# A change to a kernel

A Trainium2 kernel in Tile for eight cores. Each change is traced through the code before it is run; then its result is given, and at the end why.

## The inputs

From the reference program:

~~~python
D_MODEL = 2048
BATCH = 1
SEQ = 256
DEPTH = 2
CHUNK = 64
N_MIXERS = 4
HEAD_DIM = 128
MIX_HEADS = D_MODEL // HEAD_DIM
DIFF_QK_DIM = HEAD_DIM // 2
Q_BLOCK = 128
N_BUCKETS = 32
BUCKET_MAX_DIST = 128
GMLP_WIDTH = D_MODEL
GMLP_BLOCK = 128
GMLP_GROUPS = MIX_HEADS
SWA_WINDOW = 128
SWA_WINDOW_CHUNKS = SWA_WINDOW // CHUNK
SWA_KV_HEADS = MIX_HEADS // 4
SSM_WIDTH = D_MODEL // 2
SSM_GROUP = 16
SSM_GROUPS = SSM_WIDTH // SSM_GROUP
SSM_STATE = 64
MEM_LEN = 256
MEM_HEADS = 4
MEM_WIDTH = MEM_HEADS * HEAD_DIM
FFN_HIDDEN = ((8 * D_MODEL // 3 + 255) // 256) * 256
A_PROJ = 2 * MIX_HEADS * 2 * DIFF_QK_DIM + MIX_HEADS * HEAD_DIM
A_OUT = MIX_HEADS * HEAD_DIM
B_PROJ = 2 * GMLP_WIDTH
B_OUT = GMLP_WIDTH
C_PROJ = (MIX_HEADS + 2 * SWA_KV_HEADS) * HEAD_DIM
C_OUT = MIX_HEADS * HEAD_DIM
D_PROJ = SSM_WIDTH
D_OUT = SSM_WIDTH
EPS = 1e-6
kernel_name = 'hybrid_chunk_causal_trunk'
~~~

The reference program's inputs, by name, type and shape, before any split over the cores:

~~~text
x: bfloat16 [1, 256, 2048]
mem: bfloat16 [1, 256, 2048]
rel_bias: bfloat16 [32, 16]
norm_mix_g: bfloat16 [2, 2048]
norm_mem_g: bfloat16 [2, 2048]
norm_ffn_g: bfloat16 [2, 2048]
mem_w_kv: bfloat16 [2, 2048, 1024]
mem_q_norm_g: bfloat16 [2, 128]
mem_k_norm_g: bfloat16 [2, 128]
ffn_w_gate: bfloat16 [2, 2048, 5632]
ffn_w_up: bfloat16 [2, 2048, 5632]
ffn_w_down: bfloat16 [2, 5632, 2048]
a_w_in: bfloat16 [1, 2048, 6656]
a_w_out: bfloat16 [1, 2560, 2048]
a_q_norm_g: bfloat16 [1, 64]
a_k_norm_g: bfloat16 [1, 64]
a_lambda_q1: bfloat16 [1, 64]
a_lambda_k1: bfloat16 [1, 64]
a_lambda_q2: bfloat16 [1, 64]
a_lambda_k2: bfloat16 [1, 64]
a_subln_g: bfloat16 [1, 128]
b_w_in: bfloat16 [1, 2048, 4608]
b_w_out: bfloat16 [1, 2560, 2048]
b_ln_g: bfloat16 [1, 2048]
b_ln_b: bfloat16 [1, 2048]
b_w_s: bfloat16 [1, 16, 128, 128]
b_b_s: bfloat16 [1, 16, 128]
c_w_in: bfloat16 [0, 2048, 3584]
c_w_out: bfloat16 [0, 2560, 2048]
c_q_norm_g: bfloat16 [0, 128]
c_k_norm_g: bfloat16 [0, 128]
c_sinks: bfloat16 [0, 16]
d_w_in: bfloat16 [0, 2048, 1536]
d_w_out: bfloat16 [0, 1536, 2048]
d_lambda_re: bfloat16 [0, 64, 64]
d_lambda_im: bfloat16 [0, 64, 64]
d_log_dt: bfloat16 [0, 64]
d_B_re: bfloat16 [0, 64, 64, 16]
d_B_im: bfloat16 [0, 64, 64, 16]
d_C_re: bfloat16 [0, 64, 16, 64]
d_C_im: bfloat16 [0, 64, 16, 64]
d_D: bfloat16 [0, 64, 16]
d_glu_w: bfloat16 [0, 1024, 2048]
d_glu_b: bfloat16 [0, 2048]
~~~

## The kernel

This version passes the check below. Parts that the changes do not touch are left out, as marked.

~~~python
import numpy as np
import ml_dtypes
from contextlib import ExitStack
from concourse import mybir
import concourse.bass as bass
BF = mybir.dt.bfloat16
F32 = mybir.dt.float32
AF = mybir.ActivationFunctionType
ALU = mybir.AluOpType
AX = mybir.AxisListType
A8 = ("core_a", "core_b", "hbm")
EPS = 1e-6
T = 128
D = 2048
HID = 704
PAYO = 320
PAYX = 272
UNIT = 3072
RING = 11
NB4 = 13
def input_shard_spec():
    return {
# ... lines 23 to 35 left out
def _buckets():
    edges = [8, 12, 16, 23, 32, 46, 64, 91]
    res = []
    for rel in range(-255, 129):
        n = abs(rel)
        b = n if n < 8 else 7 + sum(n >= e for e in edges)
        res.append(b + (16 if rel > 0 else 0))
    return res
def kernel(tc, ins, outs):
    with ExitStack() as es:
        _body(tc, tc.nc, ins, outs, es)
def _body(tc, nc, ins, outs, es):
    G = [list(range(8))]
    pid = nc.partition_id()
    bf = ml_dtypes.bfloat16
    PE, ACT, DVE, POOL, SP = nc.tensor, nc.scalar, nc.vector, nc.gpsimd, nc.sync
# ... lines 52 to 63 left out
    big = es.enter_context(tc.sbuf_pool(name="big", bufs=NB4))
# ... lines 65 to 67 left out
    dp = es.enter_context(tc.tile_pool(name="dram", bufs=1, space=bass.MemoryType.DRAM))
    def mmt(name="mm"):
        return pm.tile([128, 512], F32, name=name, tag="mm")
    def tpt(name="tp"):
        return pt.tile([128, 512], F32, name=name, tag="tp")
    def tptb(name="tpb"):
        return pt.tile([128, 1024], BF, name=name, tag="tp")
    def b4(name, shape=(128, D), dt=BF):
        return big.tile(list(shape), dt, name=name, tag="b4")
    def rtile(name, shape=(128, 2, 128)):
        return resp.tile(list(shape), F32, name=name, tag="res")
    def at(shape, dt, name, **kw):
        return ap.tile(list(shape), dt, name=name, **kw)
    def ct(shape, dt, name):
        return cp.tile(list(shape), dt, name=name)
    o_all = [xp.tile([128, 8, PAYO], BF, name=f"oall{h}") for h in range(2)]
    x_all = [xp.tile([128, 8, PAYX], BF, name=f"xall{h}") for h in range(2)]
    rec = [[xp.tile([128, 8, 128], BF, name=f"rec{h}{j}") for j in range(2)] for h in range(2)]
    st_all = [xp.tile([128, 8, 2], F32, name=f"st{h}") for h in range(2)]
# ... lines 87 to 90 left out
    es.enter_context(tc.manual_schedule())
    def allgather(dst, src):
        s = sems.pop(0)
        inc = cc.remote_dma_broadcast_einops(dst, src, remote_sem=s, repeat="R p f -> S p R f")
        cc.wait_inc(s, inc, acquire=[dst])
    def alltoall(dst, src):
        s = sems.pop(0)
        inc = cc.remote_dma_broadcast_einops(dst, src, remote_sem=s, rearrange="R p S f -> S p R f")
        cc.wait_inc(s, inc, acquire=[dst])
# ... lines 100 to 102 left out
    def wdma(out, in_, limit=True, gate=None):
        i = SP.dma_start(out=out, in_=in_).ins
        n = flight["n"]
        if limit and len(hist) >= n:
            tc.add_manual_dep(i, hist[-n].name, sync_dep, reason="bound the weight queue")
        gate = gate or gate_next[0]
        if gate is not None:
            tc.add_manual_dep(i, gate.name, sync_dep, reason="let the exchange go first")
        hist.append(i)
        gate_next[0] = None
    gate_next = [None]
    def unit(name):
        return wp.tile([128, UNIT], BF, name=name, tag="ring", bufs=RING)
    def load_in(src, nblk, plan, name, limit):
        v = src[:, 0:nblk * 2048].rearrange("(k p) (s c) -> p k s c", p=128, s=nblk)
        tiles, used, where = {}, {}, {}
# ... lines 119 to 128 left out
        def get(k, s):
            t, o = where[k, s]
            return t[:, o:o + 256]
        yield get
    def load_x(src, nblk, t, limit):
        wdma(t[:], src[:, nblk * 2048:].rearrange("(k p) c -> p k c", p=128)[:, :, bass.ds((pid // 2) * 128, 128)], limit)
    def load_out(src, name, limit=True):
        r = []
        v = src.rearrange("(k p) c -> p k c", p=128)
        for q in range(2):
            t = unit(name)
            tv = t[:, 0:2560].rearrange("p (k c) -> p k c", c=256)
            wdma(tv, v[:, q * 10:q * 10 + 10, :], limit)
            r += [tv[:, k, :] for k in range(10)]
        return r
    def load_gu(l, grp, res):
        h0, h1 = ((0, 384), (384, 704))[grp]
        w = h1 - h0
        g = ins["ffn_w_gate"][l].rearrange("(k p) c -> p k c", p=128)
        u = ins["ffn_w_up"][l].rearrange("(k p) c -> p k c", p=128)
        in_b4 = l == 1 and grp == 1
        k = 0
        while k < 16:
            n = min(3 if in_b4 else 4, 16 - k)
            t = b4(f"gub{l}") if in_b4 else unit(f"gu{l}")
            tv = t[:, 0:n * 2 * w].rearrange("p (k c) -> p k c", c=2 * w)
            wdma(tv[:, :, 0:w], g[:, k:k + n, h0:h1])
            wdma(tv[:, :, w:2 * w], u[:, k:k + n, h0:h1])
            res += [tv[:, q, :] for q in range(n)]
            k += n
            yield
    def load_down(l, qs=range(6), gate=None):
        r = []
        s = ins["ffn_w_down"][l]
        for q in qs:
            t = b4(f"wd{l}_{q}")
            if q == 5:
                wdma(t[0:64, :], s[640:704, :], True, gate)
                wdma(t[64:128, :], s[576:640, :])
            else:
                wdma(t[:], s[q * 128:(q + 1) * 128, :], True, gate if q == qs[0] else None)
            r.append(t)
        return r
    xt, mt, wkv = [None, None], [None, None], [None, None]
    hT, hL, memT = [None] * 2, [None] * 2, [None] * 2
    wg, wl = [None] * 2, [None] * 2
    kshape = (128, 16, 128)
    xt[0] = b4("xt0")
    SP.dma_start(out=xt[0][:, 0:1024], in_=ins["x"][0, 0:128, 0:1024])
    cmat = ct([128, 256], BF, "cmat_sb")
    ACT.dma_start(out=cmat[:], in_=c_bf[:, :])
# ... lines 180 to 185 left out
    R_MEM, R_F, R_Q, R_K, R_SUB, R_MQ, R_MK, R_BS = 32, 0, 4, 5, 6, 7, 9, 11
# ... lines 187 to 192 left out
    def sm(out, in_):
        small.append((out, in_))
    for r, k in ((R_Q, "a_q_norm_g"), (R_K, "a_k_norm_g")):
        sm(rowsB[r:r + 1, :].rearrange("p (a b) -> p a b", a=2), ins[k][0:1, :].unsqueeze(1).to_broadcast([1, 2, 64]))
# ... lines 197 to 199 left out
    sm(rowsB[R_BS:R_BS + 2, :], ins["b_b_s"][0, :, :])
    sm(rowsB[R_F:R_F + 4, :], ins["norm_ffn_g"].rearrange("l (o p) -> (l o) p", p=128))
    sm(rb[:], ins["rel_bias"][:, :])
    sm(ohs[:], c_oh[:, :])
    for i, k in enumerate(("a_lambda_q1", "a_lambda_q2", "a_lambda_k1", "a_lambda_k2")):
        sm(lv[:, i, :], ins[k][0:1, :])
    def smalls(n):
        for _ in range(n):
            if small:
                o, i = small.pop(0)
                POOL.dma_start(out=o, in_=i)
    w0 = []
    for h in range(2):
        mt[h] = b4(f"mt{h}")
    wkv[0] = b4("wkv0", kshape)
    hT[0], hL[0] = b4("hT0", kshape), b4("hL0", kshape)
    memT[0], memT[1] = b4("memT0", kshape), b4("memT1", kshape)
    wg[0], wl[0] = b4("wg0", kshape), b4("wl0", kshape)
    wx0 = b4("wx0", kshape)
    xt[1] = b4("xt1")
    hT[1], hL[1] = b4("hT1", kshape), b4("hL1", kshape)
    wkv[1] = b4("wkv1", kshape)
    wg[1] = b4("wg1", kshape)
    def load_kv(l, gate=None):
        wdma(wkv[l][:], ins["mem_w_kv"][l].rearrange("(k p) c -> p k c", p=128), False, gate)
    smalls(14)
    x0b = []
    plan0 = [(0, 0, 0, 4), (0, 1, 0, 4), (0, 2, 0, 4), (1, 0, 4, 8), (1, 1, 4, 8), (1, 2, 4, 8),
             (2, 0, 8, 16), (3, 1, 8, 16), (2, 2, 8, 12), (3, 2, 12, 16)]
    for r in load_in(ins["a_w_in"][0], 3, plan0, "win0", False):
        if r == (0, 0) and not x0b:
            x0b.append(SP.dma_start(out=xt[0][:, 1024:2048], in_=ins["x"][0, 0:128, 1024:2048]))
        if r == (0, 2):
            SP.dma_start(out=xt[1][:], in_=ins["x"][0, 128:256, :])
        if r == (1, 2):
            SP.dma_start(out=mt[0][:], in_=ins["mem"][0, 0:128, :])
            SP.dma_start(out=mt[1][:], in_=ins["mem"][0, 128:256, :])
            load_kv(0)
        w0 = r
    load_x(ins["a_w_in"][0], 3, wx0, False)
    load_kv(1)
    epst = ct([128, 1], F32, "epst")
    DVE.memset(epst[:], EPS)
    mhalf = ct([128, 2], F32, "mhalf")
    DVE.memset(mhalf[:], -0.5)
    ones_b = ct([128, 128], BF, "ones_b")
    DVE.memset(ones_b[:], 1.0)
    ones_f = ct([128, 128], F32, "ones_f")
    DVE.memset(ones_f[:], 1.0)
    identf = ct([128, 128], F32, "identf")
    actb = [at([128, 6, 128], BF, f"actb{i}") for i in range(2)]
    for t in actb:
        POOL.memset(t[64:128, 5, :], 0.0)
    gvA = ct([128, 64], F32, "gvA")
    gm1 = ct([128, 2], F32, "gm1")
    gv = ct([128, 32], F32, "gv")
    gder = ct([128, 5], F32, "gder")
    def prep_a():
        DVE.tensor_copy(identf[:], ident)
        gp = tptb("gpa")
        PE.transpose(gp[:, 0:32], rowsA[:], ident[0:32, 0:32])
        DVE.tensor_copy(gvA[:, 0:32], gp[:, 0:32])
    def prep_m():
        gp = tptb("gpm")
        PE.transpose(gp[:, 0:32], rowsM[:], ident[0:32, 0:32])
        DVE.tensor_copy(gvA[:, 32:64], gp[:, 0:32])
    nlam = ct([128, 1], F32, "nlam")
    bias = [ct([128, 256], BF, f"bias{h}") for h in range(2)]
    bdr = dp.tile([2, 384], BF, name="bdr")
    bvec = at([2, 384], BF, "bvec", tag="m1", bufs=5)
    def prep_b():
        gp = tptb("gpb")
        PE.transpose(gp[:, 0:32], rowsB[:], ident[0:32, 0:32])
        bp = tpt("bp")
        PE.matmul(bp[0:2, 0:384], lhsT=rb[:], rhs=ohs[:], start=True, stop=True)
        DVE.tensor_copy(gv[:], gp[:, 0:32])
        ACT.activation(bvec[:], bp[0:2, 0:384], AF.Copy)
        DVE.tensor_copy(gm1[:], gvA[:, bass.ds(pid * 2 + 16, 2)])
        DVE.memset(gder[:], 0.0)
        DVE.tensor_scalar(gder[0:64, 0:1], gv[0:64, R_Q:R_Q + 1], 0.125, None, ALU.mult)
        DVE.tensor_scalar(gder[64:128, 1:2], gv[64:128, R_Q:R_Q + 1], 0.125, None, ALU.mult)
        DVE.tensor_scalar(gder[:, 2:3], gv[:, R_SUB:R_SUB + 1], 0.8, None, ALU.mult)
        DVE.tensor_scalar(gder[:, 3:5], gv[:, R_MQ:R_MQ + 2], 128.0 ** -0.5, None, ALU.mult)
    def prep_l():
        lprod = at([1, 2, 64], F32, "lprod", tag="m1", bufs=5)
        DVE.tensor_tensor(lprod[:], lv[:, 0:2, :], lv[:, 2:4, :], ALU.mult)
        lsum = at([1, 2], F32, "lsum")
        DVE.tensor_reduce(lsum[:], lprod[:], AX.X, ALU.add)
        lexp = at([1, 2], F32, "lexp")
        ACT.activation(lexp[:], lsum[:], AF.Exp)
        nlam1 = at([1, 1], F32, "nlam1")
        DVE.scalar_tensor_tensor(nlam1[:], lexp[:, 1:2], -0.2, lexp[:, 0:1], ALU.add, ALU.subtract)
        return nlam1
    def prep_c(nlam1):
        nlp = tpt("nlp")
        PE.matmul(nlp[:, 0:1], lhsT=ones_f[0:1, :], rhs=nlam1[:], start=True, stop=True)
        DVE.tensor_copy(nlam[:], nlp[:, 0:1])
    def bias_dma():
        SP.dma_start(out=bdr[:], in_=bvec[:])
        for h in range(2):
            src = bdr[h:h + 1, 0:256]
            SP.dma_start(out=bias[h][:], in_=bass.AP(src.tensor, src.offset, [[1, 128], [1, 256]]))
    def bias_mask():
        for h in range(2):
            POOL.memset(bias[h][64:128, 192:256], -1e30)
    def rstd_act(dst, src, scale):
        ACT.activation(dst, src, AF.Ln, scale=scale, bias=epst[:, 0:1])
        ACT.activation(dst, dst, AF.Exp, scale=-0.5)
    kvt, qzt = b4("kvt", (128, 4, 256), F32), b4("qzt", (128, 2, 2, 2, 128), F32)
    kT = [kvt[:, h, :].rearrange("p (a t) -> p a t", a=2) for h in range(2)]
    vv = [kvt[:, 2 + h, :] for h in range(2)]
    qz = [qzt[:, h] for h in range(2)]
    qx = [ct([128, 128], F32, f"qx{h}") for h in range(2)]
    qsel = ct([128, 128], F32, "qsel")
    toff = (pid % 2) * 64
    def eps_sel(dst, ss, mul, add):
        val = at([128, 1], F32, "epv", bufs=2)
        POOL.tensor_scalar(val[:], ss, mul, add, ALU.mult, ALU.add)
        POOL.tensor_scalar(dst, identf[:, bass.ds(toff, 64)], val[:, 0:1], None, ALU.mult)
    def tok_rstd(src, junk, sel=None):
        ss = at([128, 1], F32, "ss", bufs=2)
        ACT.activation(junk, src, AF.Square, accum_out=ss[:])
        if sel is not None:
            eps_sel(sel, ss[:], 128.0 * EPS / D, 128.0 * EPS * EPS)
        rs = at([128, 1], F32, "rs0", bufs=4)
        rstd_act(rs[:], ss[:], 1.0 / D)
        return rs
    rsx, rsm = [None, None], [None, None]
    def x_trans(h):
        tps = []
        for g in range(2):
            ps = tptb("xtp")
            for k in range(8):
                PE.transpose(ps[:, k * 128:(k + 1) * 128], xt[h][:, (g * 8 + k) * 128:(g * 8 + k + 1) * 128], ident)
            tps.append(ps)
        pieces = []
        def sub(q):
            xg, sl_ = pieces[q]
            (DVE, POOL)[h].tensor_tensor(hL[h][:, sl_, :], xg[:], hT[h][:, sl_, :], ALU.subtract)
        for q in range(4):
            g, o = q // 2, (q % 2) * 512
            xg = at([128, 4, 128], F32, "xgt", tag="t2", bufs=4)
            sl_ = slice(q * 4, q * 4 + 4)
            DVE.tensor_tensor(xg[:], tps[g][:, o:o + 512].rearrange("p (k t) -> p k t", t=128),
                              gvA[:, sl_].unsqueeze(2).to_broadcast([128, 4, 128]), ALU.mult)
            ACT.activation(hT[h][:, sl_, :], xg[:], AF.Copy)
            pieces.append((xg, sl_))
            if q > 0:
                sub(q - 1)
        sub(3)
    def x_sq(h):
        rsx[h] = tok_rstd(xt[h][:], wg[1][:].rearrange("p k t -> p (k t)"), qsel[:, h * 64:h * 64 + 64])
    ps_q, ps_v = [None, None], []
    def in_mm(h, ks, extra=()):
        if ps_q[h] is None:
            ps_q[h] = mmt("qk")
            ps_v.append(mmt("vx"))
        pv = ps_v[h][:, 0:256]
        for src, lo in ((hT, 0), (hL, 1)):
            for s in range(3 - lo):
                for k in ks:
                    if s < 2:
                        PE.matmul(ps_q[h][:, s * 256:s * 256 + 256], lhsT=src[h][:, k, :], rhs=w0(k, s),
                                  start=k == 0 and lo == 0 and s == 0, stop=k == 15 and lo == 1 and s == 1)
                    else:
                        PE.matmul(pv, lhsT=src[h][:, k, :], rhs=w0(k, 2), start=k == 0, stop=k == 15)
                    if extra:
                        extra.pop(0)()
        while extra:
            extra.pop(0)()
    ps_xq = []
    def in_mmx(h):
        if h == 0:
            ps_xq.append(mmt("xq"))
        def one(src, k):
            PE.matmul(ps_xq[0][:, h * 64:h * 64 + 64], lhsT=wx0[:, k, :], rhs=src[h][:, k, bass.ds(toff, 64)],
                      start=src is hT and k == 0, stop=src is hL and k == 15)
        return [lambda src=src, k=k: one(src, k) for src in (hT, hL) for k in range(16)]
    def in_norm(h):
        rs = rsx[h]
        ps1 = ps_q[h]
        sq = at([128, 512], F32, "sqq", tag="ft", bufs=3)
        ss = at([128, 8], F32, "ss9", bufs=2)
        ACT.activation(sq[:], ps1[:], AF.Square, scale=rs[:, 0:1])
        DVE.tensor_reduce(ss[:], sq[:].rearrange("p (g d) -> p g d", d=64), AX.X, ALU.add)
        yield
        r8 = at([128, 8], F32, "r9", bufs=2)
        rstd_act(r8[:], ss[:], 1.0 / 64)
        yield
        DVE.tensor_scalar(r8[:], r8[:], rs[:, 0:1], None, ALU.mult)
        qn = at([128, 512], F32, "qn", tag="ft", bufs=3)
        DVE.tensor_tensor(qn[:].rearrange("p (g d) -> p g d", d=64),
                          ps1[:].rearrange("p (g d) -> p g d", d=64),
                          r8[:].unsqueeze(2).to_broadcast([128, 8, 64]), ALU.mult)
        yield qn
    def v_copy(h):
        ACT.activation(vv[h], ps_v[h][:, 0:256], AF.Copy, scale=rsx[h][:, 0:1])
    def in_qt(h, qn):
        tp = tpt("qkt")
        for b in range(4):
            PE.transpose(tp[:, b * 128:(b + 1) * 128], qn[:, b * 128:(b + 1) * 128], identf[:])
        ACT.activation(kvt[:, h, :], tp[:, 256:512], AF.Copy, scale=gv[:, R_K:R_K + 1])
        for i in range(2):
            DVE.tensor_scalar(qz[h][:, :, i, :], tp[:, 0:256].rearrange("p (a t) -> p a t", t=128),
                              gder[:, i:i + 1], None, ALU.mult)
    def q_norm(l, h, px, n, dst):
        DVE.tensor_scalar(qx[h][:, 0:n], px[:, 0:n], gder[:, 3 + l:4 + l], None, ALU.mult)
        sq = at([128, 128], BF, "qsq", bufs=2)
        ACT.activation(sq[:, 0:n], px[:, 0:n], AF.Square)
        def fin():
            PE.matmul(dst, lhsT=qsel[:, 0:n], rhs=ones_f[:, 0:1], start=True, stop=False)
            PE.matmul(dst, lhsT=sq[:, 0:n], rhs=ones_b[:, 0:1], start=False, stop=True)
            r = at([128, 1], F32, "qr", bufs=2)
            DVE.tensor_scalar(r[0:n], dst, 1.0 / 128, None, ALU.mult)
            POOL.tensor_tensor(r[0:n], r[0:n], mhalf[0:n, 0:1], ALU.pow)
            return r
        return fin
    def mem_sq(h):
        rsm[h] = tok_rstd(mt[h][:], (wg, wl)[h][0][:].rearrange("p k t -> p (k t)"))
    def mem_trans(h):
        for g in range(2):
            ps = tptb("mtp")
            for k in range(8):
                PE.transpose(ps[:, k * 128:(k + 1) * 128], mt[h][:, (g * 8 + k) * 128:(g * 8 + k + 1) * 128], ident)
            dst = memT[h][:, g * 8:(g + 1) * 8, :].rearrange("p k t -> p (k t)")
            DVE.tensor_copy(dst, ps[:])
    def mem_w(l, engs, qs=range(4)):
        c = R_MEM + 16 * l
        late = {}
        for q in qs:
            sl_ = slice(q * 4, q * 4 + 4)
            eng = engs[q % len(engs)]
            gain = gvA[:, c + q * 4:c + q * 4 + 4].unsqueeze(2).to_broadcast([128, 4, 128])
            if l == 1:
                eng.tensor_tensor(wg[l][:, sl_, :], wkv[l][:, sl_, :], gain, ALU.mult)
                continue
            wf = at([128, 4, 128], F32, "wf", tag="ft", bufs=3)
            eng.tensor_tensor(wf[:], wkv[l][:, sl_, :], gain, ALU.mult)
            ACT.activation(wg[l][:, sl_, :], wf[:], AF.Copy)
            if eng in late:
                late.pop(eng)()
            late[eng] = lambda eng=eng, sl_=sl_, wf=wf: eng.tensor_tensor(wl[l][:, sl_, :], wf[:], wg[l][:, sl_, :], ALU.subtract)
        for f in late.values():
            f()
    kv_dst = {0: [[x_all[0][:, :, 0:128], x_all[1][:, :, 0:128]], [x_all[0][:, :, 128:256], x_all[1][:, :, 128:256]]],
              1: [[o_all[0][:, :, h * 128:h * 128 + 128]] for h in range(2)]}
    ps_kv = [None, None]
    def mem_mm(l, lo=(0, 1), ks=range(16)):
        if ps_kv[l] is None:
            ps_kv[l] = mmt("kvp")
        for w in lo:
            for k in ks:
                for h in range(2):
                    PE.matmul(ps_kv[l][:, h * 128:(h + 1) * 128], lhsT=memT[h][:, k, :], rhs=(wg, wl)[w][l][:, k, :],
                              start=w == 0 and k == 0 and h == 0, stop=w == 1 - l and k == 15 and h == 1)
    def mem_send(l):
        ph = at([128, 256], BF, "kvh", bufs=2)
        if l == 1:
            for h in range(2):
                DVE.tensor_scalar(ph[:, h * 128:(h + 1) * 128], ps_kv[l][:, h * 128:(h + 1) * 128], rsm[h][:, 0:1], None, ALU.mult)
            allgather(o_all[0][:, :, 0:256], ph[:])
            return
        pf = at([128, 256], F32, "kvf", tag="m1", bufs=5)
        pl = at([128, 256], BF, "kvl")
        for h in range(2):
            DVE.tensor_scalar(pf[:, h * 128:(h + 1) * 128], ps_kv[l][:, h * 128:(h + 1) * 128], rsm[h][:, 0:1], None, ALU.mult)
        ACT.activation(ph[:], pf[:], AF.Copy)
        i = DVE.tensor_tensor(pl[:], pf[:], ph[:], ALU.subtract)
        allgather(x_all[0][:, :, 0:256], ph[:])
        allgather(x_all[1][:, :, 0:256], pl[:])
        return i.ins
    kmT = [ct([128, 256], F32, f"kmT{l}") for l in range(2)]
    vm = [ct([128, 256], (F32, BF)[l], f"vm{l}") for l in range(2)]
    def mem_post(l):
        ksl = at([128, 2, 128], F32, "ksl", tag="m1", bufs=5)
        sq = at([128, 256], F32, "sqm", tag="ft", bufs=3)
        ss = at([128, 2], F32, "ssm")
        vml = vm[l][:].rearrange("p (h d) -> p h d", h=2)
        sel = lambda h, j, off: kv_dst[l][h][j][:, bass.ds((pid // 2) + off, 1), :].rearrange("p o d -> p (o d)")
        for h in range(2):
            if l == 0:
                POOL.tensor_tensor(ksl[:, h, :], sel(h, 0, 0), sel(h, 1, 0), ALU.add)
            else:
                POOL.tensor_copy(ksl[:, h, :], sel(h, 0, 0))
        POOL.tensor_tensor(sq[:], ksl[:].rearrange("p h d -> p (h d)"), ksl[:].rearrange("p h d -> p (h d)"), ALU.mult)
        DVE.tensor_reduce(ss[:], sq[:].rearrange("p (h d) -> p h d", h=2), AX.X, ALU.add)
        if l == 0:
            rstd_act(ss[:], ss[:], 1.0 / 128)
        else:
            POOL.tensor_scalar(ss[:], ss[:], 1.0 / 128, EPS, ALU.mult, ALU.add)
            POOL.tensor_tensor(ss[:], ss[:], mhalf[:], ALU.pow)
        return ksl, ss
    def mem_kn(l, ksl, ss):
        vml = vm[l][:].rearrange("p (h d) -> p h d", h=2)
        sel = lambda h, j, off: kv_dst[l][h][j][:, bass.ds((pid // 2) + off, 1), :].rearrange("p o d -> p (o d)")
        for h in range(2):
            if l == 0:
                POOL.tensor_tensor(vml[:, h, :], sel(h, 0, 4), sel(h, 1, 4), ALU.add)
            else:
                POOL.tensor_copy(vml[:, h, :], sel(h, 0, 4))
        kn = at([128, 2, 128], F32, "kn", tag="m1", bufs=5)
        DVE.tensor_tensor(kn[:], ksl[:], ss[:].unsqueeze(2).to_broadcast([128, 2, 128]), ALU.mult)
        return kn
    def mem_kt(l, kn):
        tp = (mmt, tpt)[l]("kmt")
        for h in range(2):
            PE.transpose(tp[:, h * 128:(h + 1) * 128], kn[:, h, :], identf[:])
        DVE.tensor_scalar(kmT[l][:], tp[:, 0:256], gv[:, R_MK + l:R_MK + l + 1], None, ALU.mult)
    def cross_s(l, h, r, n=128):
        s = mmt("cs")
        PE.matmul(s[0:n, 0:256], lhsT=qx[h][:, 0:n], rhs=kmT[l][:], start=True, stop=True)
        nm = at([128, 1], F32, "cnm", bufs=2)
        DVE.tensor_reduce(nm[0:n], s[0:n, 0:256], AX.X, ALU.max, negate=True)
        DVE.tensor_tensor(nm[0:n], nm[0:n], r[0:n], ALU.mult)
        e = at([128, 256], F32, "ce", tag="m1", bufs=5)
        sm_ = at([128, 1], F32, "csm", bufs=2)
        ACT.activation(e[0:n], s[0:n, 0:256], AF.Exp, bias=nm[0:n, 0:1], scale=r[0:n, 0:1], accum_out=sm_[0:n])
        return e, sm_, n
    def cross_n(e, sm_, n, dt=F32):
        DVE.reciprocal(sm_[0:n], sm_[0:n])
        p = e if dt == F32 else at([128, 256], BF, "cpb", bufs=2)
        DVE.tensor_scalar(p[0:n], e[0:n], sm_[0:n, 0:1], None, ALU.mult)
        return p, dt, n
    def cross_t(e):
        e, dt, n = e
        tp = tpt("cpt") if dt == F32 else tptb("cptb")
        for b in range(2):
            PE.transpose(tp[:, b * n:(b + 1) * n], e[0:n, b * 128:(b + 1) * 128], (identf[:] if dt == F32 else ident)[0:n, 0:n])
        pT = at([128, 256], F32, "cpT", tag="m1", bufs=5) if dt == F32 else at([128, 256], BF, "cpTb", bufs=2)
        ACT.activation(pT[:, 0:2 * n], tp[:, 0:2 * n], AF.Copy)
        return pT, n
    def cross_o(l, pT, *pays):
        pT, n = pT
        o = mmt("co")
        for b in range(2):
            PE.matmul(o[:, 0:n], lhsT=vm[l][:, b * 128:(b + 1) * 128], rhs=pT[:, b * n:(b + 1) * n], start=(b == 0), stop=(b == 1))
        for i, pay in enumerate(pays):
            if l == 0:
                DVE.tensor_copy(pay[:, 256:320], o[:, i * 64:i * 64 + 64])
            else:
                ACT.activation(pay[:, 256:320], o[:, 0:64], AF.Copy)
    def attn_s(h, hd):
        nk = h + 1
        W = nk * 128
        s = mmt("as")
        sv = s[:, 0:2 * W].rearrange("p (i k) -> p i k", i=2)
        PE.matmul(sv, lhsT=jflip, rhs=bias[hd][:, 256 - W:256].unsqueeze(1).to_broadcast([128, 2, W]), start=True, stop=False)
        for i in range(2):
            for b in range(nk):
                PE.matmul(sv[:, i, b * 128:(b + 1) * 128], lhsT=qz[h][:, hd, i, :], rhs=kT[b][:, hd, :],
                          start=False, stop=(i == 1 and b == nk - 1))
        nm = at([128, 2], F32, "anm", bufs=2)
        sm_ = at([128, 2], F32, "asm", bufs=2)
        e = at([128, 2, 256], F32, "ae", tag="t2", bufs=4)
        DVE.tensor_reduce(nm[:], sv, AX.X, ALU.max, negate=True)
        for i in range(2):
            ACT.activation(e[:, i, 0:W], sv[:, i, :], AF.Exp, bias=nm[:, i:i + 1], accum_out=sm_[:, i:i + 1])
        return e, sm_
    def attn_c(h, hd, e, sm_):
        W = (h + 1) * 128
        DVE.reciprocal(sm_[:], sm_[:])
        DVE.tensor_scalar(e[:, 1, 0:W], e[:, 1, 0:W], sm_[:, 1:2], nlam[:, 0:1], ALU.mult, ALU.mult)
        DVE.scalar_tensor_tensor(e[:, 0, 0:W], e[:, 0, 0:W], sm_[:, 0:1], e[:, 1, 0:W], ALU.mult, ALU.add)
    def attn_t(h, hd, e, aT):
        W = (h + 1) * 128
        tp = tpt("atp")
        for b in range(h + 1):
            PE.transpose(tp[:, b * 128:(b + 1) * 128], e[:, 0, b * 128:(b + 1) * 128], identf[:])
        ACT.activation(aT[:, hd, 0:h + 1, :], tp[:, 0:W].rearrange("p (b t) -> p b t", t=128), AF.Copy)
    def attn_o(h, aT):
        o = mmt("ao")
        for hd in range(2):
            for b in range(h + 1):
                PE.matmul(o[:, hd * 128:(hd + 1) * 128], lhsT=vv[b][:, hd * 128:(hd + 1) * 128], rhs=aT[:, hd, b, :],
                          start=(b == 0), stop=(b == h))
        sq = at([128, 256], BF, "aosq")
        ACT.activation(sq[:], o[:, 0:256], AF.Square)
        return o, sq
    def attn_n(h, o, sq, pay):
        PE.matmul(o[:, 256:512], lhsT=ones_b[:], rhs=sq[:], start=True, stop=True)
        r = at([128, 256], F32, "aor", tag="ft", bufs=3)
        rstd_act(r[:], o[:, 256:512], 1.0 / 128)
        return DVE.scalar_tensor_tensor(pay[:, 0:256], o[:, 0:256], gder[:, 2:3], r[:], ALU.mult, ALU.mult)
    xres = []
    def own_x():
        for h in range(2):
            ps = tptb("xop")
            for j in range(2):
                PE.transpose(ps[:, j * 128:(j + 1) * 128], xo[:, h, j * 128:(j + 1) * 128], ident)
            t = rtile(f"xres{h}")
            ACT.activation(t[:].rearrange("p j t -> p (j t)"), ps[:, 0:256], AF.Copy)
            xres.append(t)
    x1, x2 = [None, None], [None, None]
    def send_x(xn, g, dst):
        pay = at([128, PAYX], BF, "xpay", bufs=2)
        sq = at([128, 2, 128], BF, "xsq", bufs=2)
        ACT.activation(sq[:], xn[:], AF.Square)
        DVE.tensor_tensor(pay[:, 0:256].rearrange("p (j t) -> p j t", j=2), xn[:],
                          g.unsqueeze(2).to_broadcast([128, 2, 128]), ALU.mult)
        DVE.memset(pay[:, 258:PAYX], 0.0)
        def fin():
            ps = tpt("xst")
            for j in range(2):
                PE.matmul(ps[:, 0:1], lhsT=sq[:, j, :], rhs=ones_b[:, 0:1], start=(j == 0), stop=(j == 1))
            DVE.tensor_copy(pay[:, 256:257], ps[:, 0:1])
            i = DVE.tensor_tensor(pay[:, 257:258], ps[:, 0:1], pay[:, 256:257], ALU.subtract)
            allgather(dst[:], pay[:])
            return i.ins
        return fin
    def recv_rstd(src, sel=None):
        ss = at([128, 1], F32, "rss", bufs=2)
        DVE.tensor_reduce(ss[:], src[:, :, 256:258], AX.XY, ALU.add)
        rs = at([128, 1], F32, "rrs", bufs=4)
        POOL.tensor_scalar(ss[:], ss[:], 1.0 / D, EPS, ALU.mult, ALU.add)
        POOL.tensor_tensor(rs[:], ss[:], mhalf[:, 0:1], ALU.pow)
        if sel is not None:
            eps_sel(sel, ss[:], 128.0 * EPS, 0.0)
        return rs
    def outproj(h, w, res):
        oa = o_all[h]
        x1[h] = rtile("x1")
        for j in range(2):
            ps = mmt("op")
            for k in range(20):
                rhs = oa[:, k // 2, (k % 2) * 128:(k % 2) * 128 + 128] if k < 16 else oa[:, 2 * (k - 16):2 * (k - 16) + 2, 256:320]
                PE.matmul(ps[:, 0:128], lhsT=w[k][:, j * 128:(j + 1) * 128], rhs=rhs, start=(k == 0), stop=(k == 19))
            DVE.tensor_tensor(x1[h][:, j, :], ps[:, 0:128], res[:, j, :], ALU.add)
    rsbt = [None, None]
    last_pay = [None, None]
    def up_dg(rs):
        dg = at([128, 128], F32, "dg")
        DVE.tensor_scalar(dg[:], identf[:], rs[:, 0:1], None, ALU.mult)
        return dg
    def up_rb(h, dg):
        rp = tpt("rsbp")
        PE.matmul(rp[:, 0:128], lhsT=ones_f[:], rhs=dg[:], start=True, stop=True)
        rsbt[h] = at([128, 128], F32, "rsb", bufs=2)
        ACT.activation(rsbt[h][:], rp[:, 0:128], AF.Copy)
    def ffn(l, h, wgu, wdn):
        xa = x_all[h]
        act = actb[h]
# ... lines 641 to 644 left out
        def tiles(w, ps, cols):
            n = len(cols)
            for i in range(16 * n):
                k, q = i // n, i % n
                PE.matmul(ps[:, q * 128:(q + 1) * 128], lhsT=w[k][:, cols[q]:cols[q] + 128], rhs=rhs(k),
                          start=(i == 0), stop=(i == 16 * n - 1))
                if i % 16 == 15:
                    yield
# ... lines 653 to 677 left out
        for j, (c0, cw) in enumerate([(0, 128), (128, 64), (192, 64)] if l == 1 and h == 1 else [(0, 128), (128, 128)]):
# ... lines 679 to 681 left out
            pd = [mmt("dn") for _ in range(nh)]
            def part(half, ks):
                ps = pd[half]
                for k in ks:
# ... lines 686 to 712 left out
    def sum_rec(h, j, res, dst):
        s_ = at([128, 128], F32, "rsum", bufs=2)
        DVE.tensor_reduce(s_[:], rec[h][j][:].rearrange("p r t -> p t r"), AX.X, ALU.add)
        DVE.tensor_tensor(dst, s_[:], res, ALU.add)
# ... lines 717 to 720 left out
    def gmlp_load():
        SP.dma_start(out=wsl[:], in_=ins["b_w_s"][0].rearrange("g i j -> i g j"))
        SP.dma_start(out=lng[:], in_=ins["b_ln_g"][0:1, :].to_broadcast([128, 256]))
        SP.dma_start(out=lnb[:], in_=ins["b_ln_b"][0:1, :].to_broadcast([128, 256]))
    def gmlp_prep():
        tp = tptb("wst")
        for g in range(2):
            PE.transpose(tp[:, g * 128:(g + 1) * 128], wsl[:, g, :], ident)
        DVE.tensor_copy(wsT[:].rearrange("p g t -> p (g t)"), tp[:, 0:256])
        DVE.memset(wsT[64:128, :, 0:64], 0.0)
# ... lines 731 to 746 left out
    def in1_v(h, rs):
        ACT.activation(vg[h][:], ps_u[h][0][:, 0:256], AF.Gelu, scale=rs[:, 0:1])
        bs = at([128, 6], F32, "bns", bufs=2)
        DVE.bn_stats(bs[:], vg[h][:])
        mv = at([128, 2], F32, "mv", bufs=2)
        i = DVE.bn_aggr(mv[:], bs[:])
        allgather(st_all[h][:], mv[:])
        return i.ins
    def in1_u(h, rs):
        ACT.activation(uu[h][:], ps_u[h][1][:, 0:256], AF.Gelu, scale=rs[:, 0:1])
    def gmlp_ln(h):
        st = st_all[h]
        mean = st[:, :, 0:1].rearrange("p r o -> p (r o)")
        var = st[:, :, 1:2].rearrange("p r o -> p (r o)")
        mu = at([128, 1], F32, "mu", bufs=2)
        DVE.tensor_reduce(mu[:], mean, AX.X, ALU.add)
        DVE.tensor_scalar(mu[:], mu[:], 0.125, None, ALU.mult)
        dv = at([128, 8], F32, "dv", bufs=2)
        DVE.tensor_scalar(dv[:], mean, mu[:, 0:1], None, ALU.subtract)
        DVE.tensor_tensor(dv[:], dv[:], dv[:], ALU.mult)
        DVE.tensor_tensor(dv[:], dv[:], var, ALU.add)
        vs = at([128, 1], F32, "vs", bufs=2)
        DVE.tensor_reduce(vs[:], dv[:], AX.X, ALU.add)
        POOL.tensor_scalar(vs[:], vs[:], 0.125, EPS, ALU.mult, ALU.add)
        POOL.tensor_tensor(vs[:], vs[:], mhalf[:, 0:1], ALU.pow)
        return mu, vs
    def gmlp_vn(h, mu, vs):
        t1 = at([128, 256], F32, "gt1", tag="ft", bufs=3)
        DVE.scalar_tensor_tensor(t1[:], vg[h][:], mu[:, 0:1], lng[:], ALU.subtract, ALU.mult)
        vn = at([128, 256], BF, "vn")
        DVE.scalar_tensor_tensor(vn[:], t1[:], vs[:, 0:1], lnb[:], ALU.mult, ALU.add)
        return vn
    def gmlp_mm(h, vn):
        ps = mmt("gm")
        for g in range(2):
            PE.matmul(ps[:, g * 128:(g + 1) * 128], lhsT=wsT[:, g, :], rhs=vn[:, g * 128:(g + 1) * 128], start=True, stop=True)
        og = at([128, 256], BF, "og")
        for g in range(2):
            DVE.scalar_tensor_tensor(og[:, g * 128:(g + 1) * 128], ps[:, g * 128:(g + 1) * 128],
                                     gv[:, R_BS + g:R_BS + g + 1], uu[h][:, g * 128:(g + 1) * 128], ALU.add, ALU.mult)
        return og
    def gmlp_t(og, pay):
        tp = tptb("ogt")
        for g in range(2):
            PE.transpose(tp[:, g * 128:(g + 1) * 128], og[:, g * 128:(g + 1) * 128], ident)
        return ACT.activation(pay[:, 0:256], tp[:, 0:256], AF.Copy).ins
    def opay():
        return at([128, PAYO], BF, "opay", bufs=2)
    def act_set(n):
        ACT.preload_act_table_set(n)
    def run(gen, n=99):
        for _ in range(n):
            if next(gen, "end") == "end":
                break
    def x2first(h):
        x2[h] = rtile("x2")
        sum_rec(h, 0, x1[h][:, 0, :], x2[h][:, 0, :])
    def x2half(h):
        sum_rec(h, 1, x1[h][:, 1, :], x2[h][:, 1, :])
        return send_x(x2[h], gm1[:, 0:2], x_all[h])
    EXPLN = "natural_log_exp_and_others"
    act_set(EXPLN)
    prep_a()
    x_trans(0)
    in_mm(0, range(0, 4))
    x_trans(1)
    in_mm(0, range(4, 8))
    mem_sq(0)
    prep_m()
    mem_trans(0)
    in_mm(1, range(0, 4))
    mem_sq(1)
    mem_trans(1)
    mem_w(0, (DVE, POOL, DVE, DVE))
    in_mm(1, range(4, 8))
    prep_b()
    x_sq(0)
    mem_mm(0)
    gate0 = mem_send(0)
    x_sq(1)
    nl1 = prep_l()
    bias_dma()
    load_kv(1, gate0)
    wout0 = load_out(ins["a_w_out"][0], "wout0", False)
    xo = at([128, 2, 256], BF, "xo", tag="m1", bufs=5)
    SP.dma_start(out=xo[:], in_=ins["x"][0, :, bass.ds(pid * 256, 256)].rearrange("(h t) c -> t h c", h=2))
    gmlp_load()
    wgu0 = [[], []]
    g0 = load_gu(0, 0, wgu0[0])
    g1 = load_gu(0, 1, wgu0[1])
    for _ in range(3):
        next(g0)
    in_mm(0, range(8, 16), in_mmx(0))
    qg = in_norm(0)
    next(qg)
    next(qg)
    mp = mem_post(0)
    qn = next(qg)
    bias_mask()
    in_mm(1, range(8, 11), in_mmx(1))
    qf = q_norm(0, 0, ps_xq[0], 128, ps_xq[0][:, 128:129])
    kn = mem_kn(0, *mp)
    in_qt(0, qn)
    v_copy(0)
    mem_kt(0, kn)
    qr = qf()
    in_mm(1, range(11, 12))
    prep_c(nl1)
    e00 = attn_s(0, 0)
    e01 = attn_s(0, 1)
    mem_w(1, (POOL, POOL), range(4))
    ce = cross_s(0, 0, qr)
    in_mm(1, range(12, 14))
    attn_c(0, 0, *e00)
    attn_c(0, 1, *e01)
    ce = cross_n(*ce)
    in_mm(1, range(14, 16))
    qg = in_norm(1)
    next(qg)
    aT = at([128, 2, 2, 128], F32, "aT", tag="t2", bufs=4)
    attn_t(0, 0, e00[0], aT)
    attn_t(0, 1, e01[0], aT)
    pT = cross_t(ce)
    next(qg)
    qn = next(qg)
    o0, sq0 = attn_o(0, aT)
    pays = [opay(), opay()]
    cross_o(0, pT, *pays)
    gate_next[0] = attn_n(0, o0, sq0, pays[0]).ins
    next(g0)
    for _ in range(2):
        next(g1)
    allgather(o_all[0][:], pays[0][:])
    in_qt(1, qn)
    v_copy(1)
    own_x()
    mem_mm(1, (0,), range(0, 8))
    e10 = attn_s(1, 0)
    e11 = attn_s(1, 1)
    outproj(0, wout0, xres[0])
    finA = send_x(x1[0], gv[:, R_F:R_F + 2], x_all[0])
    mem_mm(1, (0,), range(8, 16))
    gate_next[0] = finA()
    for _ in range(2):
        next(g1)
    flight["n"] = 2
    wdn0 = load_down(0)
    attn_c(1, 0, *e10)
    attn_c(1, 1, *e11)
    attn_t(1, 0, e10[0], aT := at([128, 2, 2, 128], F32, "aT", tag="t2", bufs=4))
    attn_t(1, 1, e11[0], aT)
    o1, sq1 = attn_o(1, aT)
    attn_n(1, o1, sq1, pays[1])
    allgather(o_all[1][:], pays[1][:])
    fA = ffn(0, 0, wgu0, wdn0)
    run(fA, 1)
    mem_send(1)
    run(fA, 5)
    act_set("silu_and_others")
    run(fA, 5)
    gmlp_prep()
    outproj(1, wout0, xres[1])
    finB = send_x(x1[1], gv[:, R_F:R_F + 2], x_all[1])
    run(fA, 1)
    finB()
    flight["n"] = 3
    wx1 = b4("wx1", kshape)
    load_x(ins["b_w_in"][0], 2, wx1, True)
    plan1 = [(0, 1, 0, 8), (0, 1, 8, 12), (1, 1, 12, 16), (1, 0, 0, 8), (2, 0, 8, 16)]
    gw1 = load_in(ins["b_w_in"][0], 2, plan1, "win1", True)
    for _ in range(3):
        next(gw1)
    run(fA, 4)
    mp1 = mem_post(1)
    kn1 = mem_kn(1, *mp1)
    run(fA)
    wgu1 = [[], []]
    gen1 = load_gu(1, 0, wgu1[0])
    gen2 = load_gu(1, 1, wgu1[1])
    flight["n"] = 2
    gate_next[0] = last_pay[0]
    for r in gw1:
        w1 = r
    for _ in range(2):
        next(gen2)
    x2first(0)
    fB = ffn(0, 1, wgu0, wdn0)
    run(fB, 3)
    def mixer1(h, fill, loads):
        fin = x2half(h)
        fill(2)
        gate = fin()
        loads(0, gate)
        fill(3)
        act_set("gelu_and_others")
        rs = recv_rstd(x_all[h], qsel[:, 0:64])
        mm = in1_mm(h, w1, wx1)
        next(mm)
        loads(1, in1_v(h, rs))
        next(mm)
        qf = q_norm(1, h, ps_u[h][2], 64, ps_u[h][2][0:64, 64:65])
        in1_u(h, rs)
        act_set("exp_and_others")
        if h == 0:
            mem_kt(1, kn1)
        fill(1)
        qr = qf()
        mv = gmlp_ln(h)
        ce = cross_s(1, h, qr, 64)
        vn = gmlp_vn(h, *mv)
        ce = cross_n(*ce, BF)
        act_set("silu_and_others")
        fill(2)
        pT = cross_t(ce)
        og = gmlp_mm(h, vn)
        pay = opay()
        fill(2)
        cross_o(1, pT, pay)
        loads(2, gmlp_t(og, pay))
        allgather(o_all[h][:], pay[:])
        fill(2)
        outproj(h, late["wout1"], x2[h])
        fin = send_x(x1[h], gv[:, R_F + 2:R_F + 4], x_all[h])
        fill(1)
        loads(3, fin())
        to_tok(h)
    xtok = [None, None]
    def to_tok(h):
        tp = tpt("xtk")
        for j in range(2):
            PE.transpose(tp[:, j * 128:(j + 1) * 128], x1[h][:, j, :], identf[:])
        xtok[h] = rtile("xtok", (128, 256))
        ACT.activation(xtok[h][:], tp[:, 0:256], AF.Copy)
    late = {}
    def load_late(part, gate):
        gate_next[0] = gate
        if part == 0:
            flight["n"] = 3
            late["wout1"] = load_out(ins["b_w_out"][0], "wout1")
        elif part == 1:
            for _ in range(2):
                next(gen1)
        else:
            for g in ((gen1, gen1), (gen2, gen2, gen2, gen2))[part - 2]:
                next(g)
    mixer1(0, lambda n: run(fB, n), load_late)
    run(fB)
    wdn1 = []
    def load_last(part, gate):
        if part < 2:
            wdn1.extend(load_down(1, (range(0, 3), range(3, 6))[part], gate))
    x2first(1)
    fA = ffn(1, 0, wgu1, wdn1)
    run(fA, 3)
    mixer1(1, lambda n: run(fA, n), load_last)
    run(fA)
    def sum_pe(src, res, dst, w):
        ps = mmt("fs")
        for r in range(8):
            PE.matmul(ps[:, 0:w], lhsT=ident, rhs=src[:, r, :], start=(r == 0), stop=(r == 7))
        DVE.tensor_tensor(dst, ps[:, 0:w], res, ALU.add)
    def final(h, pieces):
        fo = at([128, 256], BF, "fo", bufs=2)
        for c0, w, store in pieces:
            sl_ = slice(c0, c0 + w)
            src = rec[h][c0 // 128][:, :, c0 % 128:c0 % 128 + w]
            if w == 128:
                sum_rec(h, c0 // 128, xtok[h][:, sl_], fo[:, sl_])
            else:
                sum_pe(src, xtok[h][:, sl_], fo[:, sl_], w)
            allgather(f_all[h][:, :, sl_], fo[:, sl_])
            if store is not None:
                a, b = store
                dst = outs[0][0, h * 128:(h + 1) * 128, :].rearrange("p (r f) -> p r f", r=8)
                SP.dma_start(out=dst[:, :, a:b], in_=f_all[h][:, :, a:b])
    fB = ffn(1, 1, wgu1, wdn1)
    run(fB, 7)
    final(0, [(0, 128, None), (128, 128, (0, 256))])
    run(fB)
    final(1, [(0, 128, None), (128, 64, None), (192, 64, (0, 256))])
~~~

## The check

Each version is built for the chip and then run in the instruction-level simulator with its race detector on. The run must end, and the outputs must be finite and agree with the reference within bounds. A version can fail by a data race, a semaphore race, a deadlock, NaN or inf, wrong values, a read of memory that it has not written, or a refusal by the build. The simulator fills memory that was never written with NaN and refuses most reads of bytes that still belong to an earlier tile. Tile gives a tile its slot at its first write; tiles of one tag take their slots in the order in which the code first writes them, while other ready work may be reordered; a deadlock over slots is found when the kernel is built. The race detector takes semaphore waits and drains, with what follows from them, as order. Queue order serves between TensorE's matmuls and transposes, except in the row-tile case below; on another engine it does not order a compute instruction's write after an earlier compute instruction's read, whatever the distance. It also counts as data races, when nothing orders them, two engines on one PSUM bank and 32-partition quadrant, reads included; two matmuls from different row tiles of one tiling mode into one bank and quadrant; and two Pool instructions in which different Q7 cores both read or both write the same 16 partitions, the cores being counted from each operand's start partition. A wait on an engine's compute instruction covers its earlier compute instructions. Most reads of SBUF or PSUM bytes last written under another tensor's name are refused, padding included.

## Change 1, to the kernel above

~~~diff
--- before.py
+++ after.py
@@ -235,9 +235,9 @@
             SP.dma_start(out=mt[0][:], in_=ins["mem"][0, 0:128, :])
             SP.dma_start(out=mt[1][:], in_=ins["mem"][0, 128:256, :])
             load_kv(0)
+        if r == (3, 1):
+            load_x(ins["a_w_in"][0], 3, wx0, False)
         w0 = r
-    load_x(ins["a_w_in"][0], 3, wx0, False)
-    load_kv(1)
     epst = ct([128, 1], F32, "epst")
     DVE.memset(epst[:], EPS)
     mhalf = ct([128, 2], F32, "mhalf")
@@ -348,33 +348,34 @@
                 sub(q - 1)
         sub(3)
     def x_sq(h):
-        rsx[h] = tok_rstd(xt[h][:], wg[1][:].rearrange("p k t -> p (k t)"), qsel[:, h * 64:h * 64 + 64])
+        rsx[h] = tok_rstd(xt[h][:], xt[h][:], qsel[:, h * 64:h * 64 + 64])
     ps_q, ps_v = [None, None], []
-    def in_mm(h, ks, extra=()):
+    def in_mm(h, ks, ss=(0, 1, 2)):
         if ps_q[h] is None:
             ps_q[h] = mmt("qk")
             ps_v.append(mmt("vx"))
         pv = ps_v[h][:, 0:256]
         for src, lo in ((hT, 0), (hL, 1)):
-            for s in range(3 - lo):
+            for s in ss[:3 - lo] if len(ss) == 3 else ss:
                 for k in ks:
                     if s < 2:
                         PE.matmul(ps_q[h][:, s * 256:s * 256 + 256], lhsT=src[h][:, k, :], rhs=w0(k, s),
                                   start=k == 0 and lo == 0 and s == 0, stop=k == 15 and lo == 1 and s == 1)
-                    else:
+                    elif lo == 0:
                         PE.matmul(pv, lhsT=src[h][:, k, :], rhs=w0(k, 2), start=k == 0, stop=k == 15)
-                    if extra:
-                        extra.pop(0)()
-        while extra:
-            extra.pop(0)()
     ps_xq = []
-    def in_mmx(h):
-        if h == 0:
-            ps_xq.append(mmt("xq"))
-        def one(src, k):
-            PE.matmul(ps_xq[0][:, h * 64:h * 64 + 64], lhsT=wx0[:, k, :], rhs=src[h][:, k, bass.ds(toff, 64)],
-                      start=src is hT and k == 0, stop=src is hL and k == 15)
-        return [lambda src=src, k=k: one(src, k) for src in (hT, hL) for k in range(16)]
+    hx = []
+    def hx_copy():
+        for src in (hT, hL):
+            t = b4("hx", kshape)
+            for h in range(2):
+                DVE.tensor_copy(t[:, :, h * 64:h * 64 + 64], src[h][:, :, bass.ds(toff, 64)])
+            hx.append(t)
+    def in_mmx():
+        ps_xq.append(mmt("xq"))
+        for i in range(2):
+            for k in range(16):
+                PE.matmul(ps_xq[0][:, 0:128], lhsT=wx0[:, k, :], rhs=hx[i][:, k, :], start=i == 0 and k == 0, stop=i == 1 and k == 15)
     def in_norm(h):
         rs = rsx[h]
         ps1 = ps_q[h]
@@ -415,7 +416,7 @@
             return r
         return fin
     def mem_sq(h):
-        rsm[h] = tok_rstd(mt[h][:], (wg, wl)[h][0][:].rearrange("p k t -> p (k t)"))
+        rsm[h] = tok_rstd(mt[h][:], mt[h][:])
     def mem_trans(h):
         for g in range(2):
             ps = tptb("mtp")
@@ -535,9 +536,10 @@
             PE.matmul(o[:, 0:n], lhsT=vm[l][:, b * 128:(b + 1) * 128], rhs=pT[:, b * n:(b + 1) * n], start=(b == 0), stop=(b == 1))
         for i, pay in enumerate(pays):
             if l == 0:
-                DVE.tensor_copy(pay[:, 256:320], o[:, i * 64:i * 64 + 64])
+                last = DVE.tensor_copy(pay[:, 256:320], o[:, i * 64:i * 64 + 64])
             else:
-                ACT.activation(pay[:, 256:320], o[:, 0:64], AF.Copy)
+                last = ACT.activation(pay[:, 256:320], o[:, 0:64], AF.Copy)
+        return last.ins
     def attn_s(h, hd):
         nk = h + 1
         W = nk * 128
@@ -811,21 +813,27 @@
     in_mm(0, range(0, 4))
     x_trans(1)
     in_mm(0, range(4, 8))
-    mem_sq(0)
+    x_sq(0)
     prep_m()
     mem_trans(0)
     in_mm(1, range(0, 4))
+    mem_sq(0)
+    prep_b()
+    nl1 = prep_l()
+    hx_copy()
+    mem_trans(1)
     mem_sq(1)
-    mem_trans(1)
     mem_w(0, (DVE, POOL, DVE, DVE))
-    in_mm(1, range(4, 8))
-    prep_b()
-    x_sq(0)
+    bias_dma()
+    in_mm(0, range(8, 16), (0,))
+    in_mm(0, range(8, 16), (1,))
+    qg = in_norm(0)
+    next(qg)
+    next(qg)
     mem_mm(0)
+    qn = next(qg)
     gate0 = mem_send(0)
     x_sq(1)
-    nl1 = prep_l()
-    bias_dma()
     load_kv(1, gate0)
     wout0 = load_out(ins["a_w_out"][0], "wout0", False)
     xo = at([128, 2, 256], BF, "xo", tag="m1", bufs=5)
@@ -836,74 +844,72 @@
     g1 = load_gu(0, 1, wgu0[1])
     for _ in range(3):
         next(g0)
-    in_mm(0, range(8, 16), in_mmx(0))
-    qg = in_norm(0)
-    next(qg)
-    next(qg)
-    mp = mem_post(0)
-    qn = next(qg)
+    in_qt(0, qn)
+    in_mmx()
     bias_mask()
-    in_mm(1, range(8, 11), in_mmx(1))
-    qf = q_norm(0, 0, ps_xq[0], 128, ps_xq[0][:, 128:129])
-    kn = mem_kn(0, *mp)
-    in_qt(0, qn)
-    v_copy(0)
-    mem_kt(0, kn)
-    qr = qf()
-    in_mm(1, range(11, 12))
     prep_c(nl1)
     e00 = attn_s(0, 0)
     e01 = attn_s(0, 1)
-    mem_w(1, (POOL, POOL), range(4))
-    ce = cross_s(0, 0, qr)
-    in_mm(1, range(12, 14))
+    qf = q_norm(0, 0, ps_xq[0], 128, ps_xq[0][:, 128:129])
+    in_mm(0, range(8, 16), (2,))
+    v_copy(0)
     attn_c(0, 0, *e00)
+    mp = mem_post(0)
     attn_c(0, 1, *e01)
-    ce = cross_n(*ce)
-    in_mm(1, range(14, 16))
-    qg = in_norm(1)
-    next(qg)
+    kn = mem_kn(0, *mp)
+    in_mm(1, range(4, 7))
     aT = at([128, 2, 2, 128], F32, "aT", tag="t2", bufs=4)
     attn_t(0, 0, e00[0], aT)
     attn_t(0, 1, e01[0], aT)
+    qr = qf()
+    in_mm(1, range(7, 8))
+    mem_kt(0, kn)
+    o0, sq0 = attn_o(0, aT)
+    in_mm(1, range(8, 9))
+    ce = cross_s(0, 0, qr)
+    mem_w(1, (POOL, POOL), range(4))
+    pays = [opay(), opay()]
+    attn_n(0, o0, sq0, pays[0])
+    in_mm(1, range(9, 12))
+    ce = cross_n(*ce)
     pT = cross_t(ce)
-    next(qg)
-    qn = next(qg)
-    o0, sq0 = attn_o(0, aT)
-    pays = [opay(), opay()]
-    cross_o(0, pT, *pays)
-    gate_next[0] = attn_n(0, o0, sq0, pays[0]).ins
+    in_mm(1, range(12, 14))
+    gate_next[0] = cross_o(0, pT, *pays)
     next(g0)
     for _ in range(2):
         next(g1)
     allgather(o_all[0][:], pays[0][:])
+    in_mm(1, range(14, 16))
+    qg = in_norm(1)
+    for _ in range(3):
+        qn = next(qg)
+    own_x()
+    mem_mm(1, (0,), range(0, 16))
+    outproj(0, wout0, xres[0])
+    finA = send_x(x1[0], gv[:, R_F:R_F + 2], x_all[0])
     in_qt(1, qn)
     v_copy(1)
-    own_x()
-    mem_mm(1, (0,), range(0, 8))
-    e10 = attn_s(1, 0)
-    e11 = attn_s(1, 1)
-    outproj(0, wout0, xres[0])
-    finA = send_x(x1[0], gv[:, R_F:R_F + 2], x_all[0])
-    mem_mm(1, (0,), range(8, 16))
     gate_next[0] = finA()
     for _ in range(2):
         next(g1)
     flight["n"] = 2
     wdn0 = load_down(0)
+    e10 = attn_s(1, 0)
+    e11 = attn_s(1, 1)
     attn_c(1, 0, *e10)
     attn_c(1, 1, *e11)
+    fA = ffn(0, 0, wgu0, wdn0)
+    run(fA, 2)
+    mem_send(1)
     attn_t(1, 0, e10[0], aT := at([128, 2, 2, 128], F32, "aT", tag="t2", bufs=4))
     attn_t(1, 1, e11[0], aT)
+    run(fA, 1)
     o1, sq1 = attn_o(1, aT)
+    run(fA, 1)
     attn_n(1, o1, sq1, pays[1])
     allgather(o_all[1][:], pays[1][:])
-    fA = ffn(0, 0, wgu0, wdn0)
-    run(fA, 1)
-    mem_send(1)
-    run(fA, 5)
     act_set("silu_and_others")
-    run(fA, 5)
+    run(fA, 7)
     gmlp_prep()
     outproj(1, wout0, xres[1])
     finB = send_x(x1[1], gv[:, R_F:R_F + 2], x_all[1])
@@ -952,12 +958,12 @@
         fill(1)
         qr = qf()
         mv = gmlp_ln(h)
+        vn = gmlp_vn(h, *mv)
         ce = cross_s(1, h, qr, 64)
-        vn = gmlp_vn(h, *mv)
         ce = cross_n(*ce, BF)
-        act_set("silu_and_others")
         fill(2)
         pT = cross_t(ce)
+        act_set("silu_and_others")
         og = gmlp_mm(h, vn)
         pay = opay()
         fill(2)
@@ -982,8 +988,8 @@
         gate_next[0] = gate
         if part == 0:
             flight["n"] = 3
+        elif part == 1:
             late["wout1"] = load_out(ins["b_w_out"][0], "wout1")
-        elif part == 1:
             for _ in range(2):
                 next(gen1)
         else:
~~~

### Trace

1. Hunks in order:
 - `load_x` for wx0 moves inside the loop at `r == (3, 1)`; the early `load_kv(1)` goes (b4 tiles wx0, wkv1).
 - `x_sq` writes its junk onto `xt[h]` instead of wg[1].
 - `in_mm` takes a subset `ss` of the column blocks (PSUM qk, vx); `in_mmx` reads two new b4 tiles `hx`, filled by DVE.
 - `mem_sq` squares `mt[h]` in place.
 - `cross_o` returns its last copy.
 - The prologue is reordered: x_sq, prep_b, prep_l, bias_dma, in_norm and mem_mm.
 - The middle is reordered: attention before cross, fA earlier, mem_send(1) before the o_all[1] exchange.
 - mixer1: gmlp_vn before cross_s, the silu set later. load_late: wout1 in part 1.

2. wx0. `if r == (3, 1): load_x(...)`. The lines of load_in that yield r are partly left out. plan0 holds `(3, 1, 8, 16)`, and the kept tests `(0, 2)` and `(1, 2)` equal the first two fields of other entries. On that pattern the branch is taken once and wx0 is written. The last r is `get`, so `w0 = r` still holds. wkv1 is still written by `load_kv(1, gate0)`, ahead of its reader mem_w(1).

3. In-place squares. Does anyone read xt or mt after they are destroyed? xt[0] is read by x_trans(0), xt[1] by x_trans(1); both calls precede their x_sq. mem_trans(0) now precedes mem_sq(0), and mem_trans(1) precedes mem_sq(1). own_x reads `xo`, a separate load. The ACT write after the PE reads is a tracked dependency, and input and output coincide element by element.

4. b4 slots, 13. First writes in order: xt0, xt1, mt0, mt1, wkv0, wx0 (6); hT0, hL0, hT1, hL1 (10); memT0 (11); hx twice (13). The pool is exactly full. memT1 is 14th: xt0's last access is x_sq(0), emitted before prep_m and needing only earlier work, so its slot comes free. wg0 takes mt0 after mem_sq(0), and wl0 takes mt1 after mem_sq(1), both emitted before mem_w(0). wkv1 takes wkv0 after mem_w(0). kvt and qzt at in_qt(0): xt1 is free after x_sq(1), wg0 and wl0 after mem_mm(0). wg1 can have a remaining one, or hx or wx0 after in_mmx. No request waits on work that follows it on its own engine.

5. in_mm arithmetic. For h=0, k 0..7 use all ss; k 8..15 run with (0,), (1,) and (2,). With `(0,)` both hT and hL contribute to s=0; with `(1,)` the stop falls at lo=1, k=15, s=1; with `(2,)` hT alone writes pv and the hL pass is skipped by `elif lo == 0`. The default gives hT s=0,1,2 and hL s=0,1, as before. The only first_mm on the qk bank is at k=0, s=0; s=1 columns find clear bits and overwrite, which is the Trainium skill's PSUM rule for groups sharing a bank. For h=1 the ranges 0-4, 4-7, 7-8, 8-9, 9-12, 12-14, 14-16 cover 0..15 once each. in_norm(0) comes after `(1,)`, v_copy(0) after `(2,)`.

6. hx. `t[:, :, h*64:h*64+64]` for h=0,1 fills all 128 columns from hT/hL at toff, after x_trans(1). in_mmx starts the bank once and accumulates 32 matmuls into columns 0:128, the same layout as before. qf's `start=True` on column 128 clears only bits, not the finished data, and comes after q_norm's readers. qsel is written by x_sq(0) and x_sq(1), both emitted before.

7. PSUM mm slots; the bufs line is left out. At the second attn_s the live tiles are vx0 (not yet finished), qk1, vx1, xq, as0, as1: six. With five slots, as1 would wait for as0, which is freed by DVE and ACT reads that need no later PE work. Could slots rotate strictly? In the passing code the second attn_s tile would then have met the unfinished qk1, so released slots are taken from a free pool. Later: o0, cs, co beside qk1 and vx1 are five. kvp1 and vx1 with the op tiles fit as well.

8. Small tags. m1 (5): ohs, bvec, lprod, kvf, xo, then ksl, kn, ce, cpT in slots whose readers are already emitted; xo stays until own_x. ft (3): four wf with `late` popping the first before the fourth, then sqq, qn, sqm, aor. qn is released at in_qt(0). t2 keeps its order. rs0 holds four: rsx0, rsm0, rsm1, rsx1, exactly its bufs.

9. Ring, 11 slots. The `next(g1)` pair now precedes in_mm(1, 14..16). Units: 4 win0, 2 wout0, 4 g0, 2 g1 = 12. The 12th needs one release: win0's unit 0 (k 0..3) ended at in_mm(1, 0..4). Units 13 and 14 come after all of in_mm(1). For wout1, 8 gu0 plus 3 win1 fill the ring; it waits on gu0 units that fB, emitted ahead of outproj, releases. Ring order stays wout1, then gen1. The gate left unused by part 0 is overwritten in part 1.

10. Exchanges. mem_send(1) writes peers' `o_all[0]`; have they finished outproj(0)? It follows finA's `allgather`, whose wait_inc needs every peer's x1[0] payload. That payload derives from both outproj(0) column tiles, so the peers' PE reads are over. The engine of the wait is in cc, whose definition is left out; the call order puts the wait ahead of the send. finA's write on x_all[0], where layer 0's keys lie, follows o_all[0] from all peers, and pays[0] contains cross_o, which needs kmT[0] and vm[0], the last readers. Moving the o_all[1] exchange later removes a wait that this argument does not use.

11. Remaining data. nlam: prep_c before attn_c. bias: bias_dma after prep_b, bias_mask before attn_s. vv[0]: v_copy(0) before attn_o. vv[1], kT[1], qz[1]: in_qt(1) and v_copy(1) before attn_s(1). kmT[0] before cross_s. vm[0]: mem_kn before cross_o. qn is the third yield in both uses. `cross_o` defines last for each nonempty pays. fA still advances 11 steps (2+1+1+7) before outproj(1). The act_set moves are preloads; where Silu sits in ffn is left out.

12. Weighing: no cycle, unwritten read or stale operand was found. The riskiest new access is hx filling the b4 pool to exactly 13; `x_sq(0)`, emitted before prep_m, closes it by freeing xt0 for memT1. Next is the `(3, 1)` test on an unseen yield, supported by the sibling tests. The forecast is a pass.

Verdict before the run: it passes the check (chance of passing: 82 in 100).

### Result

The version passed the check.

## Why change 1 passed

A near version deadlocked:

~~~text
concourse.bass_interp.DeadlockException: Deadlock detected!
Tile wl0_163 (needed by I-462, InstActivation from kernel.py::321) is waiting for a slot of tag 'b4' of pool 'big' (bufs=13); all of that tag's slots are held by hL1_167, hT0_158, hT1_166, hx_435, hx_438, memT0_160, memT1_161, mt1_156, wg0_162, wg1_169, wkv0_157, wx0_164, xt1_165.
If the tiles on a line above must be live at the same time, raise bufs= for their tag or give some of them another tag.
Core 0, ins I-464, InstActivation from kernel.py::306 deadlocked waiting for instruction I-462, InstActivation from kernel.py::321 to complete in instruction I-464
[cut]
~~~

From that version to this one:

~~~diff
--- before.py
+++ after.py
@@ -349,5 +349,5 @@
         sub(3)
     def x_sq(h):
-        rsx[h] = tok_rstd(xt[h][:], wg[1][:].rearrange("p k t -> p (k t)"), qsel[:, h * 64:h * 64 + 64])
+        rsx[h] = tok_rstd(xt[h][:], xt[h][:], qsel[:, h * 64:h * 64 + 64])
     ps_q, ps_v = [None, None], []
     def in_mm(h, ks, ss=(0, 1, 2)):
@@ -417,5 +417,5 @@
         return fin
     def mem_sq(h):
-        rsm[h] = tok_rstd(mt[h][:], (wg, wl)[h][0][:].rearrange("p k t -> p (k t)"))
+        rsm[h] = tok_rstd(mt[h][:], mt[h][:])
     def mem_trans(h):
         for g in range(2):
~~~

The tight spot is tag `b4`: 13 slots, and the change adds two `hx` tiles. What keeps it buildable is that the squares overwrite their own source: `tok_rstd(xt[h][:], xt[h][:], ...)` and `tok_rstd(mt[h][:], mt[h][:])`.

In the near version the junk of x_sq(0) is `wg[1]`, which therefore takes a slot early and stays live until mem_mm(1). The junk of mem_sq(1) is `wl[0]`. The message names that pair: `wl0_163`, needed by I-462, the activation at line 321. The hunk puts `def x_sq` at line 350, and counting the printed lines back to 321 lands on the Square in `tok_rstd`. Among the 13 holders are `wg1_169`, both hx tiles and `mt1_156`. Only xt0, mt0 and hL0 of the tiles then claimed are gone. mt1 cannot be freed before I-462, which reads it. wg0 waits for mem_mm(0), which needs wl0. The hx tiles and wx0 wait for in_mmx, and xt1 for x_sq(1); both are emitted later. So the wait closes on itself.

With in-place squares, mem_sq(1) asks for no slot. wl0 is first written in mem_w(0), when mt1 is free, and wg1 only in mem_w(1).

The first kernel borrowed the same junk tiles safely: it had no hx tiles, so mt0's slot was there for wl0 at mem_sq(1). The rule is the message's: a tile's first write needs a free slot of its tag.

On a chip. No chip run of this version is shown, and a pass in the simulator leaves that open.

The trace in hindsight. Step 4 decided it with "wl0 takes mt1 after mem_sq(1)". Step 12 names the wrong closing line, "freeing xt0 for memT1": the near version freed xt0 and placed memT1 too; the missing slot was wl0's.

Step 10 is false in "the call order puts the wait ahead of the send": wait_inc as called here executes nothing and holds later accesses of its acquired buffers, and the send of mem_send(1) does not touch x_all[0]. The pass shows an order exists; it probably comes through ffn work on x_all[0], which is left out.

Step 7's "the second attn_s tile would then have met the unfinished qk1" does not hold for five slots: rotating those, the first would. The five is itself a guess.

Steps 2 and 9 rested on load_in. The result settles the (3, 1) yield and slot doubts in the simulator.

To carry over. When tiles are added to a full tag, look for instructions that borrow a not-yet-needed tile of that tag as scratch: the borrowing moves its first write forward and can wait for a slot that only the same instruction would free.
